# Multi-stage transformer forward pass with attention, convolution and Fourier mixing

A Trainium2 kernel in Tile, and a series of changes to it. Each change is traced through the code, then its result is given.

The kernel first records every instruction as an `Op` in a `Plan`, with `preds` taken from the readers and writers of each part of a `Buf`. `schedule` then plays the ops on five modelled engines, gives each `Buf` a numbered slot of its tag at its first write, and returns the slot after all ops of that `Buf` have been issued and have ended in the model. `issue` emits the ops in that order, and `place` asks Tile for a one-slot tag per planned slot. Products with weights use three float32r terms (`mm3`), and all products accumulate in eight PSUM banks, shared out as tags `mm`, `at` and `fl`. Memory keys and values for two layers are built as filler work in `mem_kv`, beside the main stages.

## The inputs

The reference program's inputs, by name, type and shape:

~~~text
x: float32 [1, 256, 1024]
ffn1_norm: float32 [1024]
ffn1_w_gate: float32 [1024, 2752]
ffn1_w_up: float32 [1024, 2752]
ffn1_w_down: float32 [2752, 1024]
mix_norm: float32 [1024]
w_in: float32 [1024, 1280]
fnet_w: float32 [4, 128, 128]
fnet_b: float32 [4, 128]
q_norm: float32 [64]
k_norm: float32 [64]
w_out: float32 [1024, 1024]
ffn2_norm: float32 [1024]
ffn2_w_gate: float32 [1024, 2752]
ffn2_w_up: float32 [1024, 2752]
ffn2_w_down: float32 [2752, 1024]
final_norm: float32 [1024]
mem_2: float32 [1, 256, 1024]
positions_2: int32 [1, 256]
norm_mix_2: float32 [2, 1024]
norm_mem_2: float32 [2, 1024]
norm_memkv_2: float32 [2, 1024]
norm_ffn_2: float32 [2, 1024]
norm_final_2: float32 [1024]
conv_w_in_2: float32 [1, 1024, 3072]
conv_w_2: float32 [1, 3, 1024]
conv_w_out_2: float32 [1, 1024, 1024]
kv_norm_2: float32 [1024]
w_kv_2: float32 [1024, 2048]
moba_w_q_2: float32 [1, 1024, 1024]
moba_w_o_2: float32 [1, 1024, 1024]
mem_w_q_2: float32 [2, 1024, 1024]
mem_w_kv_2: float32 [2, 1024, 2048]
mem_w_o_2: float32 [2, 1024, 1024]
ffn_w_gu_2: float32 [2, 1024, 5632]
ffn_w_down_2: float32 [2, 2816, 1024]
~~~

## The kernel

This version passes the check below. Parts that the changes do not touch are left out, as marked.

~~~python
import fractions
import math
from contextlib import ExitStack
import numpy as np
import concourse.bass as bass
import concourse.tile as tile
from concourse import mybir
F32 = mybir.dt.float32
F32R = mybir.dt.float32r
BF16 = mybir.dt.bfloat16
I32 = mybir.dt.int32
AF = mybir.ActivationFunctionType
ALU = mybir.AluOpType
AX = mybir.AxisListType
PSUM = bass.MemoryType.PSUM
P = 128
T = 256
D = 1024
KB = D // P
EPS = 1e-6
NEG = -3.0e38
MM, AT, FL = 3, 3, 2
TB, WR = 5, 5
HOLD = 0.5
TCK = dict()
INV_FREQ_2 = [
    "0x1.0000000000000p+0", "0x1.c2ef760000000p-2", "0x1.8d275e0000000p-3", "0x1.5dc95a0000000p-4",
    "0x1.3411900000000p-5", "0x1.0f53860000000p-6", "0x1.ddee9c0000000p-8", "0x1.a4ee400000000p-9",
    "0x1.72ba440000000p-10", "0x1.46831a0000000p-11", "0x1.1f91f00000000p-12", "0x1.fa8b840000000p-14",
    "0x1.be21880000000p-15", "0x1.88ec220000000p-16", "0x1.5a0f4e0000000p-17", "0x1.30c94e0000000p-18",
]
INS = [
    "x", "ffn1_norm", "ffn1_w_gate", "ffn1_w_up", "ffn1_w_down", "mix_norm", "w_in", "fnet_w", "fnet_b",
    "q_norm", "k_norm", "w_out", "ffn2_norm", "ffn2_w_gate", "ffn2_w_up", "ffn2_w_down", "final_norm", "mem_2",
    "positions_2", "norm_mix_2", "norm_mem_2", "norm_memkv_2", "norm_ffn_2", "norm_final_2", "conv_w_in_2",
    "conv_w_2", "conv_w_out_2", "kv_norm_2", "w_kv_2", "moba_w_q_2", "moba_w_o_2", "mem_w_q_2", "mem_w_kv_2",
    "mem_w_o_2", "ffn_w_gu_2", "ffn_w_down_2",
]
def shape_constants():
    c = {}
    i = np.arange(128)
    a = 2.0 * np.pi * ((i[:, None] * i[None, :]) % 128) / 128.0
    c["dft_c"] = np.concatenate([np.cos(a), np.sin(a)], 1).astype(np.float32)
    i = np.arange(256)
    a = 2.0 * np.pi * ((i[:, None] * i[None, :]) % 256) / 256.0
    s = 1.0 / math.sqrt(256 * 128)
    c["dft_s"] = np.concatenate([np.cos(a) * s, -np.sin(a) * s], 1).astype(np.float32)
    inv = np.float32(10000.0) ** (-np.arange(0, 32, 2, dtype=np.float32) / np.float32(32))
    inv = inv.astype(np.float32)
    rows = np.repeat(np.arange(4, dtype=np.float32), 64)
    cols = np.tile(np.arange(64, dtype=np.float32), 4)
    ang = np.stack([rows[:, None] * inv[None, :], cols[:, None] * inv[None, :]], 1).astype(np.float64)
    cs, sn = np.cos(ang), np.sin(ang)
    tab = np.stack([np.stack([cs, cs], 2), np.stack([sn, -sn], 2)], 1)
    c["rope1"] = tab.reshape(256, 128).astype(np.float32)
    c["invf"] = np.array([float.fromhex(v) for v in INV_FREQ_2], np.float32).reshape(1, 16)
    k = np.arange(128)
    c["causal"] = np.where(k[None, :] <= k[:, None], 0.0, NEG).astype(np.float32)
    c["ident"] = np.eye(128, dtype=np.float32)
    return c
ENGINES = ("sync", "tensor", "vector", "scalar", "gpsimd")
DMA_NS_PER_BYTE = 1.0 / 360.0
TABLES = {AF.Silu: 1, AF.Exp: 2, AF.Sin: 3}
class Buf:
    def __init__(self, plan, pool, shape, dt, tag, bufs, psum):
        self.plan, self.pool, self.shape, self.dt, self.tag, self.bufs, self.psum = plan, pool, shape, dt, tag, bufs, psum
        self.key = tag
        self.parts = shape[1] if not psum and len(shape) > 2 and shape[1] <= 4 else 1
        self.writer = [None] * self.parts
        self.readers = [[] for _ in range(self.parts)]
        self.tile = None
        self.ops = 0
        self.turn = None
        self.slot = self.first = None
    def view(self):
        return View(self, self.plan.proto(self.shape, self.dt), (), None)
    def place(self):
        if self.tile is None:
            tag = f"{self.tag}_{self.slot}"
            self.tile = self.pool.tile(list(self.shape), self.dt, name=self.plan.name(tag), tag=tag, bufs=1)
        return self.tile
class View:
    def __init__(self, buf, ap, chain, part):
        self.buf, self.ap, self.chain, self.part = buf, ap, chain, part
        self.shape, self.dtype = ap.shape, ap.dtype
    def _then(self, name, *a, **k):
        part = self.part
        if name == "__getitem__" and not self.chain and self.buf.parts > 1 and isinstance(a[0], tuple) and len(a[0]) > 1:
            part = a[0][1]
        return View(self.buf, getattr(self.ap, name)(*a, **k), self.chain + ((name, a, k),), part)
    def __getitem__(self, i):
        return self._then("__getitem__", i)
    def rearrange(self, p, **k):
        return self._then("rearrange", p, **k)
    def to_broadcast(self, s):
        return self._then("to_broadcast", s)
    def bitcast(self, dt):
        return self._then("bitcast", dt)
    def parts(self):
        r = range(self.buf.parts)
        if self.part is None:
            return r
        return (self.part,) if isinstance(self.part, int) else r[self.part]
    def real(self):
        ap = self.buf.place()
        for name, a, k in self.chain:
            ap = getattr(ap, name)(*a, **k)
        return ap
class Op:
    __slots__ = ("i", "eng", "method", "args", "kw", "preds", "succs", "wait", "ready", "dur", "done", "allocs", "bufs", "prio",
                 "table", "nbytes", "start")
def free_size(v):
    n = 1
    for x in v.shape[1:]:
        n *= x
    return n
class Engine:
    def __init__(self, plan, name):
        self.plan, self.name = plan, name
    def __getattr__(self, method):
        def call(*args, **kw):
            self.plan.record(self.name, method, args, kw)
        return call
class Plan:
    def __init__(self, nc):
        import concourse.bacc as bacc
        self.real = nc
        self.scratch = bacc.Bacc("TRN2", target_bir_lowering=False, num_devices=1)
        self.protos = {}
        self.ops = []
        self.n = 0
        self.offset = 0
        self.queues = {}
        for e in ENGINES:
            setattr(self, e, Engine(self, e))
    def name(self, s):
        self.n += 1
        return f"{s}_{self.n}"
    def proto(self, shape, dt):
        k = (tuple(shape), str(dt))
        if k not in self.protos:
            self.protos[k] = self.scratch.dram_tensor(f"proto{len(self.protos)}", tuple(shape), dt, kind="ExternalInput").ap()
        return self.protos[k]
    def tile(self, pool, shape, dt, tag, bufs, psum=False):
        return Buf(self, pool, tuple(shape), dt, tag, bufs, psum).view()
    def cost(self, op, outs, ins):
        o = outs[0] if outs else None
        e, m = op.eng, op.method
        if m == "dma_start":
            return {"sync": 565, "scalar": 667, "gpsimd": 1050}[e]
        n = free_size(o)
        psum = any(v.buf.psum for v in ins)
        if e == "tensor":
            if m == "transpose":
                return 109
            rate = 4.0 if ins[1].dtype == F32 else 4.0 if ins[1].dtype == F32R and n < 256 else 1.0
            return rate * (n / 2.4) + 2.3 if n > 8 else 55
        if e == "scalar":
            t = (51 if psum else 93) + n / 1.2
            for k in ("scale", "bias", "accum_out"):
                t += 93 if isinstance(op.kw.get(k), View) else 0
            return t
        if e == "gpsimd":
            return 300 + 165 * n if n <= 32 else 200 + 2 * n
        if m == "tensor_reduce":
            n = free_size(ins[0])
        fast = m in ("tensor_copy", "tensor_scalar") and not psum
        t = 68 + n / (1.92 if fast else 0.96)
        if m in ("tensor_scalar", "scalar_tensor_tensor") and len(ins) > (1 if m == "tensor_scalar" else 2):
            t += 62
        return t + (8 * n if m == "reciprocal" else 0)
    def record(self, eng, method, args, kw):
        op = Op()
        op.i, op.eng, op.method, op.args, op.kw = len(self.ops), eng, method, args, kw
        vs = [a for a in list(args) + list(kw.values()) if isinstance(a, View)]
        first = args[0]
        outs = [first] if isinstance(first, View) else []
        if isinstance(kw.get("accum_out"), View):
            outs.append(kw["accum_out"])
        ins = [v for v in vs if not any(v is o for o in outs)]
        op.preds, op.succs, op.allocs = {}, [], []
        op.prio = op.i + self.offset
        op.table = TABLES.get(args[2], 0) if method == "activation" else 0
        op.nbytes = 0
        if method == "dma_start":
            v = (outs or ins)[0]
            op.nbytes = v.shape[0] * free_size(v) * 4
        op.dur = self.cost(op, outs, ins)
        def after(p):
            if p is not None and p is not op:
                op.preds[p.i] = p
        for v in ins:
            for k in v.parts():
                after(v.buf.writer[k])
                v.buf.readers[k].append(op)
        for v in outs:
            b = v.buf
            if b.turn is None:
                q = self.queues.setdefault(b.key, [b.bufs, 0, 0])
                b.turn = q[1]
                q[1] += 1
                op.allocs.append(b)
                b.first = op
            for k in v.parts():
                after(b.writer[k])
                for p in b.readers[k]:
                    after(p)
                b.writer[k], b.readers[k] = op, []
        op.bufs = {id(v.buf): v.buf for v in vs}
        for b in op.bufs.values():
            b.ops += 1
        self.ops.append(op)
    def latency(self, a, b):
        if a.method == "dma_start":
            return 0
        if a.eng == b.eng:
            return 0 if a.eng == "tensor" else 130
        if b.eng == "tensor":
            return 250
        return {"tensor": 197, "vector": 130, "scalar": 148, "gpsimd": 75}.get(a.eng, 100)
    def schedule(self):
        import heapq
        ops = self.ops
        for op in ops:
            op.wait, op.ready = len(op.preds), 0.0
            for p in op.preds.values():
                p.succs.append(op)
        free = {k: list(range(q[0])) for k, q in self.queues.items()}
        turn = {k: 0 for k in self.queues}
        pending = {e: [] for e in ENGINES}
        avail = {e: [] for e in ENGINES}
        until = {e: 0.0 for e in ENGINES}
        events = [0.0]
        frees = []
        dma_free, table = 0.0, 0
        left = {}
        last = {}
        for op in ops:
            if not op.wait:
                heapq.heappush(pending[op.eng], (0.0, op.prio, op.i))
        count = 0
        order = []
        parked = {}
        early = {k: set() for k in self.queues}
        def open_for(b):
            return len(free[b.key]) > b.turn - turn[b.key] - sum(t < b.turn for t in early[b.key])
        def unpark(key):
            for x in parked.pop(key, ()):
                heapq.heappush(avail[x.eng], (x.prio, x.i))
        while events:
            now = heapq.heappop(events)
            while events and events[0] <= now:
                heapq.heappop(events)
            while frees and frees[0][0] <= now:
                b = heapq.heappop(frees)[-1]
                free[b.key].append(b.slot)
                unpark(b.key)
            moved = True
            while moved:
                moved = False
                for e in ENGINES:
                    if until[e] > now:
                        continue
                    p, a = pending[e], avail[e]
                    while p and p[0][0] <= now:
                        _, pr, i = heapq.heappop(p)
                        heapq.heappush(a, (pr, i))
                    op = None
                    while a:
                        op = ops[heapq.heappop(a)[1]]
                        for b in op.bufs.values():
                            if b.slot is None and (b.first is not op or not open_for(b)):
                                parked.setdefault(b.key, []).append(op)
                                op = None
                                break
                        if op is not None:
                            break
                    if op is None:
                        continue
                    if op.dur > 500 and e in ("vector", "scalar"):
                        soon = [r for r, pr, _ in p if pr < op.prio and r < now + HOLD * op.dur]
                        if soon:
                            heapq.heappush(a, (op.prio, op.i))
                            heapq.heappush(events, min(soon))
                            continue
                    moved = True
                    for b in op.allocs:
                        b.slot = free[b.key].pop(0)
                        early[b.key].add(b.turn)
                        while turn[b.key] in early[b.key]:
                            early[b.key].remove(turn[b.key])
                            turn[b.key] += 1
                        unpark(b.key)
                    dur = op.dur
                    if op.table and op.table != table:
                        dur += 1283
                        table = op.table
                    op.start = now
                    until[e] = now + dur
                    op.done = now + dur
                    if op.nbytes:
                        dma_free = max(dma_free, now + 1150) + op.nbytes * DMA_NS_PER_BYTE
                        op.done = dma_free + 900
                    heapq.heappush(events, until[e])
                    order.append(op)
                    count += 1
                    for b in op.bufs.values():
                        k = id(b)
                        left[k] = left.get(k, b.ops) - 1
                        last[k] = max(last.get(k, 0.0), op.done)
                        if not left[k]:
                            heapq.heappush(frees, (last[k] + 150, count, b.turn, b.tag, b))
                            heapq.heappush(events, last[k] + 150)
                    for s in op.succs:
                        s.wait -= 1
                        s.ready = max(s.ready, op.done + self.latency(op, s))
                        if not s.wait:
                            heapq.heappush(pending[s.eng], (s.ready, s.prio, s.i))
                            heapq.heappush(events, s.ready)
        assert count == len(ops), (count, len(ops))
        self.time = max(op.done for op in order)
        return order
    def issue(self, order):
        real = lambda a: a.real() if isinstance(a, View) else a
        for op in order:
            f = getattr(getattr(self.real, op.eng), op.method)
            f(*[real(a) for a in op.args], **{k: real(v) for k, v in op.kw.items()})
class Norm:
    def __init__(self, X, r, rb, post=()):
        self.X, self.r, self.rb, self.post = X, r, rb, list(post)
def halves(pairs):
    return [(h[:, i], l[:, i]) for h, l in pairs for i in range(2)]
class Net:
    def __init__(self, ctx, tc, d, c, out, dbg=None, upto=99):
        self.tc, self.nc, self.d, self.c, self.out, self.dbg = tc, Plan(tc.nc), d, c, out, dbg or {}
        self.upto = upto
        pool = lambda name, **k: ctx.enter_context(tc.tile_pool(name=name, bufs=1, **k))
        self.cst = pool("cst")
        self.xp = pool("xp")
        self.hp = pool("hp")
        self.wp = pool("wp")
        self.tp = pool("tp")
        self.kp = pool("kp")
        self.ps = pool("ps", space=PSUM)
        self.n = 0
        self.fill = False
    def new(self, pool, shape, dt, tag, bufs=1, psum=False):
        return self.nc.tile(pool, shape, dt, tag, bufs, psum)
    def const(self, shape, tag, dt=F32):
        return self.new(self.cst, shape, dt, tag)
    def bank(self, tag, bufs):
        return self.new(self.ps, [P, 2, T], F32, tag, bufs, True)
    def mm(self):
        return self.fl() if self.fill else self.bank("mm", MM)
    def at(self):
        return self.fl() if self.fill else self.bank("at", AT)
    def fl(self):
        return self.bank("fl", FL)
    def h(self, shape=(P, 2, T), dt=F32):
        return self.new(self.hp, shape, dt, "h", 23)
    def t(self, shape=(P, 2, T), dt=F32):
        tag, bufs = ("ft", 1) if self.fill else ("t", TB)
        return self.new(self.tp, shape, dt, tag, bufs)
    def s(self, shape, dt=F32):
        n = int(np.prod(shape[1:]))
        if self.fill:
            tag, bufs = "fs", 4
        elif n <= 8:
            tag, bufs = "s8", 24
        else:
            tag, bufs = "s32", 8
        return self.new(self.tp, shape, dt, tag, bufs)
    def copy(self, o, i, scale=None):
        if scale is None:
            self.nc.scalar.activation(o, i, AF.Copy)
        else:
            self.nc.scalar.activation(o, i, AF.Copy, scale=scale)
    def tt(self, o, a, b, op):
        self.nc.vector.tensor_tensor(o, a, b, op)
    def stt(self, o, a, s, b, op0, op1):
        self.nc.vector.scalar_tensor_tensor(o, a, s, b, op0=op0, op1=op1)
    def split(self, src, shape=(P, 2, T)):
        hi, lo = self.h(shape, F32R), self.h(shape, F32R)
        self.copy(hi, src)
        self.tt(lo, src, hi.bitcast(F32), ALU.subtract)
        return hi, lo
    def mm3(self, o, wh, wl, xh, xl, start, stop):
        mm = self.nc.tensor.matmul
        mm(o, wh, xh, start=start, stop=False, skip_group_check=True)
        mm(o, wl, xh, start=False, stop=False, skip_group_check=True)
        mm(o, wh, xl, start=False, stop=stop, skip_group_check=True)
    def row2(self, rb):
        return rb[:, None, :].to_broadcast([P, 2, T])
    def turn(self, o, i):
        self.nc.tensor.transpose(o, i, self.ident)
    def piece(self, src, k0, nk, c0, ncol):
# ... lines 397 to 418 left out
    def form_b(self, src, c0, X, ncol=256, offs=(0, 128)):
        ps = self.mm()
        nk, n, step = len(X), 0, 2 if self.fill else 4
        for k0 in range(0, nk, step):
            m = min(step, nk - k0)
# ... lines 424 to 431 left out
    def form_a(self, src, c0, X):
        ps = self.mm()
        n, step = 0, 2 if self.fill else 4
        for k0 in range(0, KB, step):
            wh, wl = self.piece(src, k0, step, c0, 256)
            for t in range(2):
                for k in range(step):
                    xh, xl = (a[:, t * P:(t + 1) * P] for a in X[k0 + k])
                    n += 1
                    self.mm3(ps[:, t], xh, xl, wh[:, k], wl[:, k], n == 1, n == 2 * KB)
        return ps
    def xg(self, q, src, gain, slots="x"):
# ... lines 444 to 449 left out
        else:
            hi, lo = self.h(dt=F32R), self.h(dt=F32R)
        for i in range(2):
            g = gain[:, 2 * q + i:2 * q + i + 1]
# ... lines 454 to 456 left out
    def square(self, o, src, q, gain):
        if gain is None:
            self.nc.scalar.activation(o, src, AF.Square)
        else:
            for i in range(2):
                self.nc.scalar.activation(o[:, i], src[:, i], AF.Square, scale=gain[:, 2 * q + i:2 * q + i + 1])
    def stat(self, st, q, src, gain=None):
        if q == 0:
            acc = self.new(self.tp, [P, 2, T], F32, "facc" if self.fill else "acc", 1 if self.fill else 2)
            self.square(acc, src, q, gain)
            return [acc]
        o = self.t()
        self.square(o, src, q, gain)
        if q < 3:
            self.tt(st[0], st[0], o, ALU.add)
            return st
        return st + [o]
    def meansq(self, st):
        ps = self.at()
        n = 0
        for a in st:
            for t in range(2):
                for i in range(2):
                    n += 1
                    self.nc.tensor.matmul(ps[:, 0, t:t + 1], a[:, i, t * P:(t + 1) * P], self.rdim, start=n == 1,
                                          stop=n == 4 * len(st), skip_group_check=True)
        return ps[:, 0, :2]
    def pow_m05(self, o, i, n):
        self.nc.gpsimd.tensor_tensor(o, i, self.mhalf[:, :n], ALU.pow)
    def rstd(self, v):
        e = self.s([P, 2])
        self.nc.vector.tensor_scalar(e, v, EPS, None, op0=ALU.add)
        r = self.s([P, 2]) if self.fill else self.new(self.tp, [P, 2], F32, "r", 6)
        self.pow_m05(r, e, 2)
        return r
    def bcast(self, r):
        ps = self.at()
        dg = self.t((P, 2, P))
        self.tt(dg, self.ident[:, None, :].to_broadcast([P, 2, P]), r[:, :, None].to_broadcast([P, 2, P]), ALU.mult)
        self.nc.tensor.matmul(ps[:, 0], self.ones, dg.rearrange("p a b -> p (a b)"), start=True, stop=True)
        rb = self.new(self.tp, [P, T], F32, "frb" if self.fill else "rb", 1 if self.fill else 4)
        self.copy(rb, ps[:, 0])
        return rb
    def setup(self):
# ... lines 501 to 503 left out
        for q in range(4):
            raw = self.h()
            nc.sync.dma_start(raw, d["x"][0, :, q * T:(q + 1) * T].rearrange("(t p) c -> p t c", p=P))
            xr.append(raw)
        self.ident = self.const([P, P], "ident", F32)
        nc.scalar.dma_start(self.ident, c["ident"])
# ... lines 510 to 523 left out
        X = []
        for q in range(4):
            ps = self.at() if q % 2 else self.fl()
            for i in range(2):
                for t in range(2):
                    self.turn(ps[:, i, t * P:(t + 1) * P], xr[q][:, t, i * P:(i + 1) * P])
            xq = self.new(self.xp, [P, 2, T], F32, f"x{q}")
            nc.vector.tensor_copy(xq, ps)
            self.x.append(xq)
            X.append(self.xg(q, xq, self.g_ffn1))
            st = self.stat(st, q, xq)
        r = self.rstd(self.meansq(st))
# ... lines 536 to 541 left out
        for n in lst:
            g = 0 if used[0] + sz[n] <= P else 1
            groups[g].append((n, used[g]))
            used[g] += sz[n]
        for g in range(2):
            row = self.t((P, P))
            for n, o in groups[g]:
                src = d[n]
                if len(src.shape) > 1:
                    src = src.rearrange({2: "a b -> (a b)", 3: "a b c -> (a b c)"}[len(src.shape)])
                nc.gpsimd.dma_start(row[o:o + sz[n], :], src.rearrange("(a b) -> a b", b=P))
            ps = self.fl()
# ... lines 554 to 561 left out
    def out_proj(self, src, X, scale, nxt):
        for q in range(4):
            ps = self.form_b(src, q * T, X)
            x = self.x[q]
            if scale is None:
                self.tt(x, ps, x, ALU.add)
            else:
                tmp = self.t()
                self.tt(tmp, ps, self.row2(scale), ALU.mult)
                self.tt(x, x, tmp, ALU.add)
            nxt.feed(q)
        self.cur = nxt.finish()
    def ffn(self, gate, up, down, F, nxt, half):
        n = self.cur
        H = []
        for c0 in range(0, F, 256):
# ... lines 578 to 586 left out
            self.tt(hv, ps, s, ALU.mult)
            H.append(self.split(hv))
        H = halves(H)
        if F % P:
# ... lines 591 to 596 left out
    class Next:
        def __init__(self, net, gains):
            self.net, self.gains = net, gains
            self.X = [[] for _ in gains]
            self.st = None
        def feed(self, q):
            net = self.net
            for i, g in enumerate(self.gains):
                self.X[i].append(net.xg(q, net.x[q], g, "h" if i else "x"))
            self.st = net.stat(self.st, q, net.x[q])
        def finish(self):
            net = self.net
            r = net.rstd(net.meansq(self.st))
            rb = net.bcast(r)
            ns = [Norm(halves(X), r, rb) for X in self.X]
            return ns[0] if len(ns) == 1 else ns
    class JointNext(Next):
        def __init__(self, net):
            super().__init__(net, [net.g_joint])
            self.st2 = None
        def feed(self, q):
            super().feed(q)
            self.st2 = self.net.stat(self.st2, q, self.net.x[q], self.net.gcol["final_norm"])
        def finish(self):
            net = self.net
            v1 = net.s([P, 2])
            net.nc.vector.tensor_scalar(v1, net.meansq(self.st), EPS, None, op0=ALU.add)
            v = net.s([P, 2])
            net.stt(v, v1, EPS, net.meansq(self.st2), ALU.mult, ALU.add)
            r = net.new(net.tp, [P, 2], F32, "r", 6)
            net.pow_m05(r, v, 2)
# ... lines 628 to 631 left out
            def post(q):
                if not rb1:
                    rb1.append(net.bcast(r1))
                x = net.x[q]
                for i in range(2):
                    net.stt(x[:, i], x[:, i], net.gcol["final_norm"][:, 2 * q + i:2 * q + i + 1], rb1[0], ALU.mult, ALU.mult)
            return Norm(halves(self.X[0]), r, rb, [lambda q=q: post(q) for q in range(4)])
    class FinalNext:
        def __init__(self, net):
            self.net, self.st = net, None
            self.g = net.gcol["norm_final_2"]
            self.y = []
        def feed(self, q):
# ... lines 645 to 650 left out
            for i in range(2):
                for t in range(2):
                    net.turn(ps[:, t, i * P:(i + 1) * P], y[:, i, t * P:(t + 1) * P])
            if q < 3:
                o = net.h()
                net.nc.vector.tensor_copy(o, ps)
                ps = o
            self.y.append(ps)
        def finish(self):
            net = self.net
            r = net.rstd(net.meansq(self.st))
            for q, y in enumerate(self.y):
                o = net.h()
                net.copy(o[:, 0], y[:, 0], r[:, 0:1])
                net.nc.vector.tensor_scalar(o[:, 1], y[:, 1], r[:, 1:2], None, op0=ALU.mult)
                eng = net.nc.scalar if q % 2 else net.nc.sync
                eng.dma_start(net.out[0, :, q * T:(q + 1) * T].rearrange("(t p) c -> p t c", p=P), o)
    def softmax_T(self, sc, scale, causal=False):
        nc = self.nc
# ... lines 670 to 693 left out
        for kt in range(2):
            for t in range(2):
                if kt * P < nk[t]:
                    self.turn(pt[:, kt, t * P:(t + 1) * P], p[:, t, kt * P:(kt + 1) * P])
        o = self.h()
        if causal:
# ... lines 700 to 704 left out
    def mixer(self, nxt):
        nc, d, c, cst = self.nc, self.d, self.c, self.cst
        n = self.cur
        X = n.X
# ... lines 709 to 713 left out
        for t in range(2):
            a = self.t()
            nc.gpsimd.dma_start(a, c["dft_s"][t * P:(t + 1) * P].rearrange("p (i c) -> p i c", i=2))
            dss.append(self.split(a))
        a = self.t((P, 4, P))
        nc.gpsimd.dma_start(a, d["fnet_w"].rearrange("g c d -> c g d"))
# ... lines 720 to 723 left out
        for nme in ("q_norm", "k_norm"):
# ... lines 725 to 727 left out
            self.tt(o.rearrange("p t a b -> p (t a) b"), rp.rearrange("p t a b -> p (t a) b"),
                    g[:, None, :].to_broadcast([P, 4, 64]), ALU.mult)
            tabs.append(o)
        bias = self.gcol["fnet_b"]
        M = [None] * 4
        def fnet(q, ps):
            gh, gl = self.split(ps)
            st = []
            for g in range(2):
                o = self.mm()
                hi, lo = self.h(dt=F32R), self.h(dt=F32R)
                for t in range(2):
                    tk = slice(t * P, (t + 1) * P)
                    self.mm3(o[:, t], gh[:, g, tk], gl[:, g, tk], dcs[0], dcs[1], t == 0, t == 1)
                for t in range(2):
                    self.copy(hi[:, t], o[:, t], n.r[:, t:t + 1])
                    self.stt(lo[:, t], o[:, t], n.r[:, t:t + 1], hi[:, t].bitcast(F32), ALU.mult, ALU.subtract)
                st.append((hi, lo))
            o = self.mm()
            k = 0
# ... lines 748 to 755 left out
            o = self.mm()
            hi, lo = self.h(dt=F32R), self.h(dt=F32R)
            for g in range(2):
                self.mm3(o[:, g], fw[0][:, 2 * q + g], fw[1][:, 2 * q + g], mh[:, g], ml[:, g], g == 0, g == 1)
            for g in range(2):
                b = bias[:, 2 * q + g:2 * q + g + 1]
                nc.scalar.activation(hi[:, g], o[:, g], AF.Identity, bias=b)
                self.stt(lo[:, g], o[:, g], b, hi[:, g].bitcast(F32), ALU.add, ALU.subtract)
            M[q] = (hi, lo)
        def heads(ps, nh):
# ... lines 766 to 771 left out
            ms = self.s([P, 2 * nh])
            nc.vector.tensor_reduce(ms, sq.rearrange("p t (a b) -> p (t a) b", b=64), AX.X, ALU.add)
            v = self.s([P, 2 * nh])
            nc.vector.tensor_scalar(v, ms, 1.0 / 64, EPS, op0=ALU.mult, op1=ALU.add)
            rr = self.s([P, 2 * nh])
            self.pow_m05(rr, v, 2 * nh)
            return raw, rr
        def rope(raw, nh, tab):
            v = raw.rearrange("p t (a b) -> p t a b", b=64)
            t1, t2 = self.h((P, 2, nh * 64)), self.t((P, 2, nh * 64))
            for i, o in enumerate((t1, t2)):
                self.tt(o.rearrange("p t (a b) -> p t a b", b=64), v,
                        tab[:, :, i][:, :, None, :].to_broadcast([P, 2, nh, 64]), ALU.mult)
            f = lambda a, i: a.rearrange("p t (a h c) -> p (t a) h c", h=2, c=16)[:, :, i]
            for i in range(2):
                self.tt(f(t1, i), f(t1, i), f(t2, 1 - i), ALU.add)
            return t1
        kv = self.form_a(d["w_in"], 1024, X)
        V = self.h((P, 2, P))
# ... lines 791 to 798 left out
        for e in range(2):
            dup = self.h((P, 2, 2, 64))
            nc.vector.tensor_copy(dup, kr[:, :, None, e * 64:(e + 1) * 64].to_broadcast([P, 2, 2, 64]))
            for t in range(2):
                self.turn(kps[:, e, t * P:(t + 1) * P], dup[:, t].rearrange("p a b -> p (a b)"))
        kT = self.h()
        self.copy(kT, kps)
        def qheads(c0):
            raw, rr = heads(self.form_a(d["w_in"], c0, X), 4)
            rq = self.new(self.tp, [P, 4, 2], F32, "rq", 2)
            nc.vector.tensor_scalar(rq, rr.rearrange("p (t a) -> p a t", t=2), 0.125, None, op0=ALU.mult)
            qr = rope(raw, 4, tabs[0])
            ps = self.at()
            for i in range(2):
                for t in range(2):
                    self.turn(ps[:, i, t * P:(t + 1) * P], qr[:, t, i * P:(i + 1) * P])
            qT = self.h()
            self.copy(qT, ps)
            return qT, rq
        def attend(e, qT, rq):
            o = self.mm()
            for i in range(2):
                for b in range(2):
                    sl = slice(b * 64, (b + 1) * 64)
                    ps = self.at()
                    for t in range(2):
                        mm(ps[:, t], qT[sl, i, t * P:(t + 1) * P], kT[sl, e, :], start=True, stop=True, skip_group_check=True)
                    pT = self.softmax_T(ps, rq[:, 2 * i + b, :])
                    for kt in range(2):
                        mm(o[sl, i], V[:, kt, e * 64:(e + 1) * 64], pT[:, kt], start=kt == 0, stop=kt == 1, skip_group_check=True)
            M[2 + e] = self.split(o)
# ... lines 830 to 836 left out
    def conv(self, nxt):
# ... lines 838 to 843 left out
        Y = []
        for q in range(4):
# ... lines 846 to 854 left out
            for i in range(2):
                j = 2 * q + i
                nc.scalar.activation(g[:, i], z[:, i, 2:], AF.Copy, scale=taps[:, 16 + j:17 + j])
                self.stt(g[:, i], z[:, i, 1:T + 1], taps[:, 8 + j:9 + j], g[:, i], ALU.mult, ALU.add)
                self.stt(g[:, i], z[:, i, 0:T], taps[:, j:j + 1], g[:, i], ALU.mult, ALU.add)
            ps = self.form_b(w, c0, n.X)
            y = self.t()
            self.tt(y, ps, g, ALU.mult)
            Y.append(self.split(y))
            if n.post:
                n.post[q]()
        self.out_proj(d["conv_w_out_2"][0], halves(Y), n.rb, nxt)
    def mem_load(self):
# ... lines 868 to 871 left out
        for q in range(4):
# ... lines 873 to 875 left out
            for i in range(2):
                for t in range(2):
                    self.turn(ps[:, i, t * P:(t + 1) * P], raw[:, t, i * P:(i + 1) * P])
            m = self.new(self.kp, [P, 2, T], F32, f"memT{q}")
            self.copy(m, ps)
            self.memT.append(m)
            st = self.stat(st, q, m)
        self.mr = self.const([P, 2], "mem_r", F32)
# ... lines 884 to 886 left out
    def mem_kv(self, l):
# ... lines 888 to 890 left out
        X = halves([self.xg(q, self.memT[q], g, "m") for q in range(4)])
        K, V = [], []
        for h in range(4):
            ps = self.form_b(w, h * T, X)
            k = self.new(self.kp, [P, 2, T], F32, f"mk{h}", 1)
            self.tt(k, ps, self.row2(self.mrb), ALU.mult)
            K.append(k)
        for h in range(4):
            ps = self.form_a(w, D + h * T, X)
            v = self.new(self.kp, [P, 2, T], F32, f"mv{h}", 1)
            for t in range(2):
                self.copy(v[:, t], ps[:, t], self.mr[:, t:t + 1])
            V.append(v)
        self.fill = False
        return K, V
    def mem_attn(self, l, nxt):
        nc, d = self.nc, self.d
        mm = nc.tensor.matmul
        K, V = self.mem_kv(l)
# ... lines 910 to 912 left out
        O = []
        def attend(h, q):
            ps = self.at()
            k = 0
            for t in range(2):
                for i in range(2):
                    mm(ps[:, t], q[:, i, t * P:(t + 1) * P], K[h][:, i], start=i == 0, stop=i == 1, skip_group_check=True)
            pT = self.softmax_T(ps, sc)
            o = self.mm()
            for i in range(2):
                for kt in range(2):
                    mm(o[:, i], V[h][:, kt, i * P:(i + 1) * P], pT[:, kt], start=kt == 0, stop=kt == 1, skip_group_check=True)
            O.append(self.split(o))
        for h in range(4):
            ps = self.form_b(d["mem_w_q_2"][l], h * T, n.X)
# ... lines 928 to 931 left out
    def rope_tables(self):
# ... lines 933 to 944 left out
        for _ in range(6):
            e = fractions.Fraction(2) ** (math.floor(math.log2(float(two_pi))) - 11)
            q = math.floor(two_pi / e) * e
            parts.append(float(q))
            two_pi -= q
        shp = [P, 2, 16]
        magic = 1.5 * 2.0 ** 23
        for _ in range(2):
            q = self.s(shp)
            nc.vector.tensor_scalar(q, a, 1.0 / (2.0 * math.pi), magic, op0=ALU.mult, op1=ALU.add)
            k = self.s(shp)
            nc.vector.tensor_scalar(k, q, magic, None, op0=ALU.subtract)
# ... lines 957 to 960 left out
            for pt in parts:
                for kk in (kh.bitcast(F32), kl):
                    b = self.s(shp)
                    self.stt(b, kk, -pt, a, ALU.mult, ALU.add)
                    a = b
        lim = 3.1415925
# ... lines 967 to 970 left out
        m2 = self.s(shp)
        nc.vector.tensor_scalar(m2, m, math.pi / 2, None, op0=ALU.add)
        self.sin2 = self.const(shp, "sin2", F32)
        self.cos2 = self.const(shp, "cos2", F32)
# ... lines 975 to 982 left out
    def moba(self, nxt):
# ... lines 984 to 987 left out
        def turned(w, c0, X):
# ... lines 989 to 998 left out
            self.tt(v[:, :, :, 0], tc_[:, :, :, 0], ts_[:, :, :, 1], ALU.subtract)
            self.tt(v[:, :, :, 1], tc_[:, :, :, 1], ts_[:, :, :, 0], ALU.add)
            ps = self.fl()
            for i in range(2):
# ... lines 1003 to 1007 left out
        O = []
# ... lines 1009 to 1021 left out
        for c0 in range(0, D, 256):
            k = turned(d["w_kv_2"], c0, nkv.X)
            ps = self.form_a(d["w_kv_2"], D + c0, nkv.X)
            V = self.h()
# ... lines 1026 to 1029 left out
    def dump(self, name):
        if name in self.dbg:
            for q in range(4):
                self.nc.gpsimd.dma_start(self.dbg[name][q * T:(q + 1) * T].rearrange("(i p) t -> p i t", p=P), self.x[q])
    def build(self):
# ... lines 1035 to 1037 left out
        N = lambda *gs: Net.Next(self, list(gs))
        l = lambda n, i: g[n][:, i * 8:(i + 1) * 8]
        FF = 2816
        gu = d["ffn_w_gu_2"]
        def s0():
            self.ffn(d["ffn1_w_gate"], d["ffn1_w_up"], d["ffn1_w_down"], 2752, N(g["mix_norm"]), True)
        def s1():
            self.mixer(N(g["ffn2_norm"]))
        def s2():
            self.ffn(d["ffn2_w_gate"], d["ffn2_w_up"], d["ffn2_w_down"], 2752, Net.JointNext(self), True)
        def s3():
            self.rope_tables()
            self.conv(N(l("norm_mem_2", 0)))
        def s4():
            self.mem_load()
            self.mem_attn(0, N(l("norm_ffn_2", 0)))
        def s5():
            self.ffn(gu[0][:, :FF], gu[0][:, FF:], d["ffn_w_down_2"][0], FF,
                     N(g["kv_norm_2"], l("norm_mix_2", 1)), False)
        def s6():
            self.moba(N(l("norm_mem_2", 1)))
        def s7():
            self.mem_attn(1, N(l("norm_ffn_2", 1)))
        def s8():
            self.ffn(gu[1][:, :FF], gu[1][:, FF:], d["ffn_w_down_2"][1], FF, Net.FinalNext(self), False)
# ... lines 1063 to 1070 left out
def kernel(**inputs):
# ... lines 1072 to 1075 left out
    def dram(name, a):
        arrays[name] = a
        return nc.dram_tensor(name, a.shape, mybir.dt.from_np(a.dtype), kind="ExternalInput").ap()
    d = {n: dram(f"in_{n}_dram", np.ascontiguousarray(inputs[n])) for n in INS}
    c = {n: dram(f"const_{n}_dram", a) for n, a in shape_constants().items()}
    out = nc.dram_tensor("out_0_dram", (1, T, D), F32, kind="ExternalOutput").ap()
# ... lines 1082 to 1087 left out
~~~

## The check

Each version is built for the chip and then run in the instruction-level simulator with its race detector on. The run must end, and the outputs must be finite and agree with the reference within bounds. A version can fail by a data race (a PSUM bank conflict among them), a semaphore race, a deadlock, NaN or inf, wrong values, a read of memory that it has not written, or a refusal by the build. The simulator fills memory that was never written with NaN and refuses most reads of bytes that still belong to an earlier tile. Tile gives a tile its slot at its first write; tiles of one tag take their slots in the order in which the code first writes them, while other ready work may be reordered; a deadlock over slots is found when the kernel is built.

## Change 1, to the kernel above

This one passes the check and is taken as given; some later changes start from it.

~~~diff
--- before.py
+++ after.py
@@ -64,14 +64,14 @@
 class Buf:
     def __init__(self, plan, pool, shape, dt, tag, bufs, psum):
         self.plan, self.pool, self.shape, self.dt, self.tag, self.bufs, self.psum = plan, pool, shape, dt, tag, bufs, psum
-        self.key = tag
+        self.key = (id(pool), tag)
         self.parts = shape[1] if not psum and len(shape) > 2 and shape[1] <= 4 else 1
         self.writer = [None] * self.parts
         self.readers = [[] for _ in range(self.parts)]
         self.tile = None
         self.ops = 0
         self.turn = None
-        self.slot = self.first = None
+        self.slot = None
     def view(self):
         return View(self, self.plan.proto(self.shape, self.dt), (), None)
     def place(self):
@@ -241,20 +241,17 @@
         count = 0
         order = []
         parked = {}
-        early = {k: set() for k in self.queues}
-        def open_for(b):
-            return len(free[b.key]) > b.turn - turn[b.key] - sum(t < b.turn for t in early[b.key])
-        def unpark(key):
-            for x in parked.pop(key, ()):
+        def unpark(key, t):
+            for x in parked.get(key, {}).pop(t, ()):
                 heapq.heappush(avail[x.eng], (x.prio, x.i))
         while events:
             now = heapq.heappop(events)
             while events and events[0] <= now:
                 heapq.heappop(events)
             while frees and frees[0][0] <= now:
-                b = heapq.heappop(frees)[-1]
+                b = heapq.heappop(frees)[2]
                 free[b.key].append(b.slot)
-                unpark(b.key)
+                unpark(b.key, turn[b.key])
             moved = True
             while moved:
                 moved = False
@@ -269,8 +266,8 @@
                     while a:
                         op = ops[heapq.heappop(a)[1]]
                         for b in op.bufs.values():
-                            if b.slot is None and (b.first is not op or not open_for(b)):
-                                parked.setdefault(b.key, []).append(op)
+                            if b.slot is None and (b.first is not op or not free[b.key] or turn[b.key] != b.turn):
+                                parked.setdefault(b.key, {}).setdefault(b.turn, []).append(op)
                                 op = None
                                 break
                         if op is not None:
@@ -286,11 +283,10 @@
                     moved = True
                     for b in op.allocs:
                         b.slot = free[b.key].pop(0)
-                        early[b.key].add(b.turn)
-                        while turn[b.key] in early[b.key]:
-                            early[b.key].remove(turn[b.key])
-                            turn[b.key] += 1
-                        unpark(b.key)
+                        unpark(b.key, turn[b.key])
+                        turn[b.key] += 1
+                        if free[b.key]:
+                            unpark(b.key, turn[b.key])
                     dur = op.dur
                     if op.table and op.table != table:
                         dur += 1283
@@ -309,7 +305,7 @@
                         left[k] = left.get(k, b.ops) - 1
                         last[k] = max(last.get(k, 0.0), op.done)
                         if not left[k]:
-                            heapq.heappush(frees, (last[k] + 150, count, b.turn, b.tag, b))
+                            heapq.heappush(frees, (last[k] + 150, k, b))
                             heapq.heappush(events, last[k] + 150)
                     for s in op.succs:
                         s.wait -= 1
~~~

## Change 2, on top of change 1

~~~diff
--- before.py
+++ after.py
@@ -200,7 +200,6 @@
                 b.turn = q[1]
                 q[1] += 1
                 op.allocs.append(b)
-                b.first = op
             for k in v.parts():
                 after(b.writer[k])
                 for p in b.readers[k]:
@@ -240,10 +239,6 @@
                 heapq.heappush(pending[op.eng], (0.0, op.prio, op.i))
         count = 0
         order = []
-        parked = {}
-        def unpark(key, t):
-            for x in parked.get(key, {}).pop(t, ()):
-                heapq.heappush(avail[x.eng], (x.prio, x.i))
         while events:
             now = heapq.heappop(events)
             while events and events[0] <= now:
@@ -251,7 +246,6 @@
             while frees and frees[0][0] <= now:
                 b = heapq.heappop(frees)[2]
                 free[b.key].append(b.slot)
-                unpark(b.key, turn[b.key])
             moved = True
             while moved:
                 moved = False
@@ -262,18 +256,19 @@
                     while p and p[0][0] <= now:
                         _, pr, i = heapq.heappop(p)
                         heapq.heappush(a, (pr, i))
-                    op = None
-                    while a:
-                        op = ops[heapq.heappop(a)[1]]
-                        for b in op.bufs.values():
-                            if b.slot is None and (b.first is not op or not free[b.key] or turn[b.key] != b.turn):
-                                parked.setdefault(b.key, {}).setdefault(b.turn, []).append(op)
-                                op = None
-                                break
-                        if op is not None:
+                    skipped, pick = [], None
+                    while a and len(skipped) < 24:
+                        pr, i = heapq.heappop(a)
+                        op = ops[i]
+                        if all(free[b.key] and turn[b.key] == b.turn for b in op.allocs):
+                            pick = op
                             break
-                    if op is None:
+                        skipped.append((pr, i))
+                    for x in skipped:
+                        heapq.heappush(a, x)
+                    if pick is None:
                         continue
+                    op = pick
                     if op.dur > 500 and e in ("vector", "scalar"):
                         soon = [r for r, pr, _ in p if pr < op.prio and r < now + HOLD * op.dur]
                         if soon:
@@ -283,10 +278,7 @@
                     moved = True
                     for b in op.allocs:
                         b.slot = free[b.key].pop(0)
-                        unpark(b.key, turn[b.key])
                         turn[b.key] += 1
-                        if free[b.key]:
-                            unpark(b.key, turn[b.key])
                     dur = op.dur
                     if op.table and op.table != table:
                         dur += 1283
~~~

The change removes `b.first` and the parking lists, and lets each engine search up to 24 available ops for one whose `op.allocs` can all take a slot in turn. Two things are to be checked: whether an op touching a `Buf` outside its `op.allocs` issues only after that `Buf` has its slot, and whether the 24-op limit never hides every op that could make progress.

`record` puts a `Buf` in `op.allocs` only for its first writer. A [P, 2, T] `Buf` in SBUF has `parts` 2, so a write to half 1 has no edge to half 0 and an empty `allocs`, and `all(...)` over nothing is true. `xg(q, self.memT[q], g, "m")` works half by half, and the `mem_kv` calls of both layers share its slots. In layer 1, q = 0, half 0 is skipped while layer 0's tile holds the slot, yet half 1 is issued.

`place` gives that tile a tag with `bufs=1`: 1 held, 0 free. Layer 0 releases it after its last `form_a` matmul. Its four V products share FL = 2 banks, emptied by `self.copy(v[:, t], ...)` on scalar. These copies, not ready when the scalar write comes up, stand behind it in scalar's written order, which `manual_schedule` keeps. Write waits for slot, slot for matmuls, matmuls for a bank, bank for copies, copies for write.

The 24-op window can hold an op back but adds no slot test, and this circle needs no full window.

Verdict: it deadlocks.

Result: the version deadlocked.

~~~text
DeadlockException: Deadlock detected!
Tile mh0_0_1140_7037 (needed by I-7038, InstActivation from kernel.py::315) is waiting for a slot of tag 'mh0_0' of pool 'kp' (bufs=1); all of that tag's slots are held by mh0_0_1121_6983.
Tile fr_0_1156_7093 (needed by I-7094, InstDMACopy from kernel.py::315) is waiting for a slot of tag 'fr_0' of pool 'wp' (bufs=1); all of that tag's slots are held by fr_0_1115_6970.
If the tiles on a line above must be live at the same time, raise bufs= for their tag or give some of them another tag.
  line 1070, in kernel: with tile.TileContext(nc, **TCK) as tc:
~~~

## Change 3, to the kernel above

~~~diff
--- before.py
+++ after.py
@@ -76,8 +76,7 @@
         return View(self, self.plan.proto(self.shape, self.dt), (), None)
     def place(self):
         if self.tile is None:
-            tag = f"{self.tag}_{self.slot}"
-            self.tile = self.pool.tile(list(self.shape), self.dt, name=self.plan.name(tag), tag=tag, bufs=1)
+            self.tile = self.pool.tile(list(self.shape), self.dt, name=self.plan.name(self.tag), tag=self.tag, bufs=self.bufs)
         return self.tile
 class View:
     def __init__(self, buf, ap, chain, part):
~~~

The change makes `place` request each tile under the shared tag with `bufs=self.bufs`, instead of a single-buffer tag per planned slot, leaving the choice of slot to Tile. Two things are to be checked: whether Tile can grant slots for every first write in the order `issue` emits without a circular wait, and whether each tag's `bufs` slots at its largest tile size fit in memory.

`schedule` never calls `place`, so the diff leaves `order` as it was. A `Buf` is touched first by its `b.first`, and only when `open_for` finds a slot. A slot returns through `frees` after `left[k]` reaches 0, when every op of the old `Buf` already stands in `order`. At any first write, at most `bufs` − 1 older tiles of the tag have ops still to come. Each slot wait in Tile, like each entry of `preds`, points back to earlier ops, and first writes of one tag keep their order. The earliest unfinished op can always proceed, so no circle closes.

`bank` makes tiles of 2 × 256 × 4 = 2048 bytes, one PSUM bank each; MM + AT + FL = 3 + 3 + 2 fills the eight banks exactly. In SBUF, `h` takes 23 × 2 KiB and `t` 5 × 2 KiB. The per-slot tags were the same slots: `free[b.key].pop(0)` and `append` pass them round as a queue, so in tags with many full-size tiles, such as `h` and `t`, each slot already had the full size, and the reserved bytes hardly grow.

Verdict: it passes the check.

Result: the version passed the check.

## Change 4, on top of change 1

This one passes the check and is taken as given; a later change starts from it.

~~~diff
--- before.py
+++ after.py
@@ -71,7 +71,7 @@
         self.tile = None
         self.ops = 0
         self.turn = None
-        self.slot = None
+        self.slot = self.first = None
     def view(self):
         return View(self, self.plan.proto(self.shape, self.dt), (), None)
     def place(self):
~~~

## Change 5, to the kernel above

~~~diff
--- before.py
+++ after.py
@@ -265,18 +265,19 @@
                     while p and p[0][0] <= now:
                         _, pr, i = heapq.heappop(p)
                         heapq.heappush(a, (pr, i))
-                    op = None
-                    while a:
-                        op = ops[heapq.heappop(a)[1]]
-                        for b in op.bufs.values():
-                            if b.slot is None and (b.first is not op or not open_for(b)):
-                                parked.setdefault(b.key, []).append(op)
-                                op = None
-                                break
-                        if op is not None:
+                    skipped, pick = [], None
+                    while a and len(skipped) < 24:
+                        pr, i = heapq.heappop(a)
+                        op = ops[i]
+                        if all(free[b.key] and turn[b.key] == b.turn for b in op.allocs):
+                            pick = op
                             break
-                    if op is None:
+                        skipped.append((pr, i))
+                    for x in skipped:
+                        heapq.heappush(a, x)
+                    if pick is None:
                         continue
+                    op = pick
                     if op.dur > 500 and e in ("vector", "scalar"):
                         soon = [r for r, pr, _ in p if pr < op.prio and r < now + HOLD * op.dur]
                         if soon:
~~~

The change replaces the parking loop's test of `op.bufs`, `b.first` and `open_for` with a search of up to 24 available ops that tests only `op.allocs`, in turn order. Two things are to be checked: whether the 24-op limit always leaves a runnable op reachable, and whether an op using a `Buf` it does not allocate is issued only after that `Buf` has been given its slot.

`while a and len(skipped) < 24` counts only ops whose `allocs` fail, and each is pushed back to `a`; an op with empty `allocs` is taken when popped. The limit loses no op, and the events below need no full window.

`xg(q, self.memT[q], g, "m")` works half by half. Its `Buf` has `parts` 2, so half 1 has no edge to half 0, and only half 0 carries the `Buf` in `allocs`. In layer 1's `mem_kv`, q = 0, half 0 is skipped while layer 0's tile holds the slot; half 1 passes untested.

`place` gives that tile a tag with `bufs=1`, so 0 slots are free until layer 0's last `form_a` matmul. The four V products of layer 0 share FL = 2 banks, which `self.copy(v[:, t], ...)` empties on scalar. Those copies are not ready when the scalar write comes up, and stand behind it in scalar's written order, which `manual_schedule` keeps. Copies wait for the write, the write for the slot, the slot for matmuls, the matmuls for a bank, the bank for the copies.

Verdict: it deadlocks.

Result: the version deadlocked.

~~~text
DeadlockException: Deadlock detected!
Tile mh0_0_1140_7037 (needed by I-7038, InstActivation from kernel.py::328) is waiting for a slot of tag 'mh0_0' of pool 'kp' (bufs=1); all of that tag's slots are held by mh0_0_1121_6983.
Tile fr_0_1156_7093 (needed by I-7094, InstDMACopy from kernel.py::328) is waiting for a slot of tag 'fr_0' of pool 'wp' (bufs=1); all of that tag's slots are held by fr_0_1115_6970.
If the tiles on a line above must be live at the same time, raise bufs= for their tag or give some of them another tag.
  line 1083, in kernel: with tile.TileContext(nc, **TCK) as tc:
~~~

## Change 6, on top of change 4

~~~diff
--- before.py
+++ after.py
@@ -262,18 +262,19 @@
                     while p and p[0][0] <= now:
                         _, pr, i = heapq.heappop(p)
                         heapq.heappush(a, (pr, i))
-                    op = None
-                    while a:
-                        op = ops[heapq.heappop(a)[1]]
-                        for b in op.bufs.values():
-                            if b.slot is None and (b.first is not op or not free[b.key] or turn[b.key] != b.turn):
-                                parked.setdefault(b.key, {}).setdefault(b.turn, []).append(op)
-                                op = None
-                                break
-                        if op is not None:
+                    skipped, pick = [], None
+                    while a and len(skipped) < 24:
+                        pr, i = heapq.heappop(a)
+                        op = ops[i]
+                        if all(free[b.key] and turn[b.key] == b.turn for b in op.allocs):
+                            pick = op
                             break
-                    if op is None:
+                        skipped.append((pr, i))
+                    for x in skipped:
+                        heapq.heappush(a, x)
+                    if pick is None:
                         continue
+                    op = pick
                     if op.dur > 500 and e in ("vector", "scalar"):
                         soon = [r for r, pr, _ in p if pr < op.prio and r < now + HOLD * op.dur]
                         if soon:
~~~

The change picks ops by scanning up to 24 entries of `avail` and testing `free` and `turn` for `op.allocs` only, no longer consulting `b.first` or filling `parked`. Two things are to be checked: whether a write to another part of a `Buf` cannot issue before the op that allocates its slot, and whether blocked ops returned to `avail` cannot fill the window and stall an engine.

`after(b.writer[k])` runs only for the parts that a view names, and `op.allocs` gets a `Buf` only at its first writer. With `parts` 2, the write to half 1 therefore has no pred in half 0 and nothing in `allocs` to test. `xg(q, self.memT[q], g, "m")` makes two such writes, and both layers' `mem_kv` calls draw on its slots. With layer 0's tile for q = 0 in use, layer 1's half 0 is refused and its half 1 is picked.

`issue` then meets half 1 first. `place` names a tag with `bufs=1`, 1 slot held by layer 0 and 0 free. Layer 0 frees it after the last of four `form_a` products for V, which share FL = 2 banks emptied by `self.copy(v[:, t], ...)` on scalar. Those copies are not yet ready and fall behind the scalar write in scalar's written order, which `manual_schedule` keeps. The write needs the slot, the slot the matmuls, the matmuls a bank, the bank the copies, and the copies the write.

Blocked ops returned to `avail` take up places in the window; this circle does not need it to be full.

Verdict: it deadlocks.

Result: the version deadlocked.

~~~text
DeadlockException: Deadlock detected!
Tile mh0_0_1140_7037 (needed by I-7038, InstActivation from kernel.py::324) is waiting for a slot of tag 'mh0_0' of pool 'kp' (bufs=1); all of that tag's slots are held by mh0_0_1121_6983.
Tile fr_0_1156_7093 (needed by I-7094, InstDMACopy from kernel.py::324) is waiting for a slot of tag 'fr_0' of pool 'wp' (bufs=1); all of that tag's slots are held by fr_0_1115_6970.
If the tiles on a line above must be live at the same time, raise bufs= for their tag or give some of them another tag.
  line 1079, in kernel: with tile.TileContext(nc, **TCK) as tc:
~~~

## Change 7, to the kernel above

~~~diff
--- before.py
+++ after.py
@@ -309,7 +309,7 @@
                         left[k] = left.get(k, b.ops) - 1
                         last[k] = max(last.get(k, 0.0), op.done)
                         if not left[k]:
-                            heapq.heappush(frees, (last[k] + 150, count, b.turn, b.tag, b))
+                            heapq.heappush(frees, (last[k] + 150, k, b))
                             heapq.heappush(events, last[k] + 150)
                     for s in op.succs:
                         s.wait -= 1
~~~

The change orders entries of the `frees` heap by release time and then `id(b)`, in place of `count`, `b.turn` and `b.tag`. Two things are to be checked: whether no two entries can tie on both time and `k`, so that `Buf` objects are never compared, and whether any order among buffers released at one time gives a valid sequence of slots in `free`.

`k = id(b)` is set in the same loop. `left[k]` starts at `b.ops` and falls by one for each op that uses the `Buf`, so it reaches 0 once and each `Buf` is pushed once. The views held by `self.ops` keep every `Buf` alive through `schedule`, so the ids are distinct. Two entries can share a time but not a time and a `k`; the comparison ends at an integer and never gets to `b`, which `heapq.heappop(frees)[-1]` still returns.

All entries with a time up to `now` are popped before any op is dispatched. `open_for` reads `len(free[b.key])`, `turn` and `early`, and `unpark` pushes onto heaps ordered by `(x.prio, x.i)`. A different order among equal times therefore leaves `order` unchanged and only permutes slot numbers. Every number in `free` is still unused or belonged to a `Buf` whose ops all stand in `order` already. Under `place`, the next tile of `{tag}_{slot}` with `bufs=1` is first written after them, so its wait points only backward and ends.

Verdict: it passes the check.

Result: the version passed the check.
